# Two-layer block: softmax attention, gated delta rule, and routed mixture of experts

A Trainium2 kernel in raw Bass, and a series of changes to it. Each change is traced through the code, then its result is given.

The kernel runs 256 tokens of width 1024 through an attention layer and a gated delta rule layer, each followed by a routed mixture of experts and layer norms. Each engine has its own instruction stream, and named semaphores with explicit counts order the streams. The sync engine streams weights through a ring of six slots, the tensor engine transposes `x` into PSUM and multiplies, the scalar engine evacuates banks and computes exponentials, and the vector engine does most of the elementwise work. Most intermediate buffers are views at fixed kilobyte offsets of one `arena`, so one set of bytes serves several phases. In the delta rule phase the heads are processed in two halves of four, and each half builds a triangular inverse in `triT` level by level.

## The inputs

The reference program's inputs, by name, type and shape:

~~~text
x: float32 [1, 256, 1024]
ab_w_in: float32 [1, 1024, 3072]
ab_w_out: float32 [1, 1024, 1024]
gdn_w_in: float32 [1, 1024, 6176]
gdn_conv_w: float32 [1, 4, 4096]
gdn_a_log: float32 [1, 16]
gdn_dt_bias: float32 [1, 16]
gdn_norm_g: float32 [1, 128]
gdn_w_out: float32 [1, 2048, 1024]
mix_ln_g: float32 [2, 1024]
mix_ln_b: float32 [2, 1024]
router_w: float32 [1024, 32]
router_bias: float32 [32]
moe_w1: float32 [2, 32, 1024, 512]
moe_w3: float32 [2, 32, 1024, 512]
moe_w2: float32 [2, 32, 512, 1024]
ffn_ln_g: float32 [2, 1024]
ffn_ln_b: float32 [2, 1024]
~~~

## The kernel

This version passes the check below. Parts that the changes do not touch are left out, as marked.

~~~python
from contextlib import ExitStack
import numpy as np
import concourse.bass as bass
from concourse import mybir
F32 = mybir.dt.float32
BF16 = mybir.dt.bfloat16
I32 = mybir.dt.int32
U32 = mybir.dt.uint32
U8 = mybir.dt.uint8
ALU = mybir.AluOpType
ACT = mybir.ActivationFunctionType
AX = mybir.AxisListType.X
P = 128
D = 1024
SEQ = 256
NT = SEQ // P
DJ = D // P
HALF = 512
ALPHA = (2.0 * 2) ** 0.25
LN_EPS = 1e-5
NEG = -1e30
DH = 64
HEADS = 16
PAIRS = HEADS // 2
ATT_SCALE = DH ** -0.5
GH = 8
C = 64
NC_ = SEQ // C
GD = 128
GDN_SCALE = GD ** -0.5
NORM_EPS = 1e-6
TAPS = 4
QKV_CH = 4096
Z_BANKS = (0, 1, 4, 5)
ROW_BANKS = (0, 4)
LEVELS = 6
NE = 32
NG = 4
EG = NE // NG
FF = 512
CAP = 64
PASSES = SEQ // CAP
NIT = PASSES * NE
OWN_HEAD, OWN_STEP = 7, 7
RING = 6
UNIT_ATT = 0
UNIT_MOE0 = UNIT_ATT + 8
UNIT_GDN = UNIT_MOE0 + 3 * NE
UNIT_MOE1 = UNIT_GDN + 16
UNITS = UNIT_MOE1 + 3 * NE
COLS = {}
# ... lines 52 to 56 left out
N_CONST = _at
# ... lines 58 to 60 left out
    def put(name, value):
        a, w = COLS[name]
        out[:, a:a + w] = value
# ... lines 64 to 85 left out
    def __init__(self, eng, sem):
        self.eng, self.sem, self.n, self.loop = eng, sem, 0, None
    def __call__(self, ins):
        ins.then_inc(self.sem, 1)
        self.n += 1
    def wait(self):
        self.eng.wait_ge(self.sem, self.n if self.loop is None else self.loop + self.n)
    def link(self, ins):
        self(ins)
        self.wait()
def build(nc, a, out):
    with ExitStack() as ctx:
        def sb(name, shape, dt=F32):
            return ctx.enter_context(nc.sbuf_tensor(name, shape, dt))
        def sem(name):
            return ctx.enter_context(nc.semaphore(name))
# ... lines 102 to 117 left out
        psum = [ctx.enter_context(nc.psum_tensor(f"bank{i}", [P, HALF], F32)) for i in range(8)]
        def k(name):
            at, w = COLS[name]
            return const[:, at:at + w]
        ident = k("ident")
        def area(kb, shape, dt=F32, size=4):
            n = int(np.prod(shape)) * size // 4
            at = int(kb * 256)
            v = arena[:, at:at + n]
            if dt != F32:
                v = v.bitcast(dt)
            if len(shape) == 1:
                return v
            names = "abcde"[:len(shape)]
            sizes = {n_: s for n_, s in zip(names[1:], shape[1:])}
            return v.rearrange(f"p ({' '.join(names)}) -> p {' '.join(names)}", **sizes)
# ... lines 134 to 159 left out
        def scratch(shape, dt=F32):
            nonlocal route_at
            n = int(np.prod(shape)) // (2 if dt == BF16 else 1)
            view = area(route_at / 256, shape, dt, 2 if dt == BF16 else 4)
            route_at += n
            return view
# ... lines 166 to 170 left out
        i8 = scratch([NT, 8], U32)
        goh = scratch([NT, NG])
        t32 = scratch([NT, NE])
        ing = scratch([NT, EG])
        loh = scratch([NT, 2, EG])
        pair = scratch([NT, EG])
        both = scratch([NT, NE])
        both_b = scratch([NT, NE], BF16)
        gs = scratch([NT])
        cnt = scratch([1])
        gq = area(0, [2, GH, SEQ])
        vtok = area(16, [NC_, GH, GD])
        ktok = area(32, [NC_, 4, GD])
        nlt = area(32, [4, NC_, P])
        tri = area(40, [4, NC_, P])
        ty = area(48, [4, NC_, P])
        triT = area(56, [4, NC_, P])
        att = area(64, [4, NC_, P])
        xc = area(32, [2, 2, TAPS - 1 + SEQ])
        cv = area(37, [2, 2, SEQ])
        ce = area(41, [2, 2, SEQ])
        vT = area(68, [2, NC_, 2, C])
        rn = area(49, [2, 2, SEQ])
        sq = area(64, [2, 2, SEQ])
        gT = area(53, [5, SEQ])
        state = y[:, 0, :].rearrange("p (h d) -> p h d", h=8)
        vnew = area(40, [2, GD])
        vdec = area(41, [2, GD])
        rres = area(42, [2, GD])
        oq = area(43, [2, GD])
        goT = area(0, [2 * GH, SEQ])
        zt = area(40, [4, HALF])
        gcol = sb("gcol", [P, 8, NC_ * GH])
        sdec = sb("sdec", [P, GH, NC_, 2])
        cw = sb("cw", [P, P])
        cw_in = area(58, [P])
        wba = area(59, [DJ, 48])
        ab = area(61, [8])
        norm_g = sb("norm_g", [P, GD])
        gcT = sb("gcT", [16, SEQ])
        flag = sb("flag", [P, 2, 2], I32)
        const_in, small_in, x_in, ln_in, gdn_in, out_done = (sem(n) for n in ("const_in", "small_in", "x_in", "ln_in", "gdn_in", "out_done"))
        slot_full = [sem(f"slot_full{i}") for i in range(RING)]
        init = sem("init")
        own_act, own_dve = sem("own_act"), sem("own_dve")
        x_ready = sem("x_ready")
        xT_ps, xT_sb = sem("xT_ps"), sem("xT_sb")
        y_sb, var_sb, rstd_sb = sem("y_sb"), sem("var_sb"), sem("rstd_sb")
        mix_ps = sem("mix_ps")
# ... lines 220 to 224 left out
        part_act, left_sb, xs_sb, flag_sb = sem("part_act"), sem("left_sb"), sem("xs_sb"), sem("flag_sb")
        cw_ps, cw_sb = sem("cw_ps"), sem("cw_sb")
        ba_ps, ba_exp, ba_ab, ba_sp, gc_sb, col_ps, col_sb, col_exp = (
            sem(n) for n in ("ba_ps", "ba_exp", "ba_ab", "ba_sp", "gc_sb", "col_ps", "col_sb", "col_exp"))
        cv_ps, xc_sb, cv_sb, ce_sb, si_sb, sq_sb, ss_ps, qk_sb, vt_ps, vt_sb = (
            sem(n) for n in ("cv_ps", "xc_sb", "cv_sb", "ce_sb", "si_sb", "sq_sb", "ss_ps", "qk_sb", "vt_ps", "vt_sb"))
        row_ps, dm_sb, dt_sb, kk_ps, kk_sb = (sem(n) for n in ("row_ps", "dm_sb", "dt_sb", "kk_ps", "kk_sb"))
        ly_ps, ly_sb, tl_ps, tri_sb, tt_ps, tt_sb = (
            sem(n) for n in ("ly_ps", "ly_sb", "tl_ps", "tri_sb", "tt_ps", "tt_sb"))
        kt_ps, kt_sb, ks_ps, r_sb, oq_sb, tr2_ps, vn_sb, vd_sb, ao_ps, ao_sb, su_ps, st_sb = (
            sem(n) for n in ("kt_ps", "kt_sb", "ks_ps", "r_sb", "oq_sb", "tr2_ps", "vn_sb", "vd_sb", "ao_ps", "ao_sb",
                             "su_ps", "st_sb"))
        tri_init, dec_exp = sem("tri_init"), sem("dec_exp")
# ... lines 238 to 259 left out
        def moe_sems(name):
            return [sem(f"{name}_{s}") for s in ("pick", "gathered", "xe", "gpt", "w1_used", "h_ps", "sig", "hm", "hT_ps",
                                                 "hT", "y_ps", "y", "own", "scattered")]
# ... lines 263 to 267 left out
        def rows(w, cols):
            return w[:, cols].rearrange("(p j) n -> p j n", j=DJ)
        def tiles(w, cols):
            return w[:, cols].rearrange("(c p) n -> p c n", p=P)
        def expert_parts(layer, e):
            w1 = a["moe_w1"][layer, bass.ds(e, 1)].rearrange("a (p j) f -> (a p) j f", j=DJ)
            w3 = a["moe_w3"][layer, bass.ds(e, 1)].rearrange("a (p j) f -> (a p) j f", j=DJ)
            w2 = a["moe_w2"][layer, bass.ds(e, 1)].rearrange("a (h p c) n -> (a p) h (c n)", h=2, c=2)
            return w1, w3, w2
        def w2_view(slot):
            return ring[:, slot].rearrange("p (h q) n -> p h (q n)", h=2).rearrange("p h (c n) -> p h c n", c=2)
        @block.sync
        def _(sp):
# ... lines 281 to 294 left out
            def load(u, src):
                if u >= RING:
                    sp.wait_ge(*consumed(u - RING))
                sp.dma_start(ring[:, u % RING], src).then_inc(slot_full[u % RING], 16)
            def part(m, slot):
                dst = ring[:, slot]
                return dst.rearrange("p (h q) n -> p h (q n)", h=2) if m == 2 else dst
# ... lines 302 to 332 left out
            sp.dma_start(x[:], a["x"].rearrange("b (t p) d -> p (b t) d", p=P)).then_inc(x_in, 16)
            sp.dma_start(const[:], a["const"]).then_inc(const_in, 16)
            for g in range(2):
                for w in range(3):
# ... lines 337 to 352 left out
            sp.wait_ge(out_done, 16 * NT)
        @block.gpsimd
        def _(pool):
            def load_ln(n, g, b):
                pool.dma_start(lnp[:, 0], g.partition_broadcast(P)).then_inc(ln_in, 16)
                pool.dma_start(lnp[:, 1], b.partition_broadcast(P)).then_inc(ln_in, 16)
            def parts(layer):
                for t in range(NT):
                    pool.wait_ge(part_act, 4 * layer + t + 1)
                    nc.gpsimd.tensor_tensor(out=res[:, t].rearrange("p (j q) -> p j q", j=DJ),
                                            in0=x[:, t].rearrange("p (q j) -> p j q", j=DJ), in1=xs[:, t, 0],
                                            op=ALU.subtract).then_inc(left_sb, 1)
                for t in range(NT):
                    pool.wait_ge(part_act, 4 * layer + 2 + t + 1)
                    nc.gpsimd.tensor_tensor(out=xs[:, t, 2], in0=res[:, t].rearrange("p (j q) -> p j q", j=DJ),
                                            in1=xs[:, t, 1], op=ALU.subtract).then_inc(xs_sb, 1)
            nc.gpsimd.memset(zeros_b[:], 0.0).then_inc(init, 1)
            nc.gpsimd.memset(flag[:], 0).then_inc(init, 1)
            nc.gpsimd.memset(eps[:], NORM_EPS).then_inc(init, 1)
            load_ln(0, a["mix_ln_g"][0], a["mix_ln_b"][0])
            pool.dma_start(levels_in, a["levels"].rearrange("p (n q) -> p n q", n=LEVELS)).then_inc(small_in, 16)
            pool.dma_start(rw[:], a["router_w"].rearrange("(p j) e -> p j e", j=DJ)).then_inc(small_in, 16)
            pool.dma_start(rbias[:], a["router_bias"].partition_broadcast(P)).then_inc(small_in, 16)
            pool.dma_start(norm_g[:], a["gdn_norm_g"][0].partition_broadcast(P)).then_inc(small_in, 16)
            pool.wait_ge(x_ready, 2)
            load_ln(1, a["ffn_ln_g"][0], a["ffn_ln_b"][0])
            parts(0)
            pool.wait_ge(x_ready, 4)
            pool.dma_start(cw_in, a["gdn_conv_w"][0].rearrange("w (c p) -> (w c) p", p=P)).then_inc(gdn_in, 16)
            nc.gpsimd.memset(wba, 0.0).then_inc(init, 1)
            pool.wait_ge(init, 4)
            for i, at in enumerate((0, 32)):
                src = a["gdn_w_in"][0][:, QKV_CH + 2048 + 16 * i:QKV_CH + 2048 + 16 * (i + 1)]
                pool.dma_start(wba[:, :, at:at + 16], src.rearrange("(p j) n -> p j n", j=DJ)).then_inc(gdn_in, 16)
            pool.dma_start(ab[32:48, 0:1], a["gdn_dt_bias"].rearrange("o h -> h o")).then_inc(gdn_in, 16)
            pool.dma_start(ab[32:48, 1:2], a["gdn_a_log"].rearrange("o h -> h o")).then_inc(gdn_in, 16)
            for n in range(2):
                nc.gpsimd.memset(xc[:, n, :, 0:TAPS - 1], 0.0).then_inc(init, 1)
            pool.wait_ge(const_in, 16)
            pool.wait_ge(col_ps, 1)
            pool.wait_ge(cw_ps, 1)
            for h in range(GH):
                if h == 4:
                    pool.wait_ge(tr2_ps, 16)
                nc.gpsimd.tensor_copy(triT[:, h % 4], ident.unsqueeze(1).to_broadcast([P, NC_, P])).then_inc(init, 1)
            pool.wait_ge(tl_ps, 2 * (LEVELS - 1) * 4)
            load_ln(2, a["mix_ln_g"][1], a["mix_ln_b"][1])
            pool.wait_ge(x_ready, 6)
            load_ln(3, a["ffn_ln_g"][1], a["ffn_ln_b"][1])
            parts(1)
        @block.tensor
        def _(pe):
            mm, transpose = nc.tensor.matmul, nc.tensor.transpose
            zeros_row = zeros_b[:].unsqueeze(1).to_broadcast([P, 4, P])
            def slot_ready(u):
                pe.wait_ge(slot_full[u % RING], 16 * (u // RING + 1))
            def transpose_x(n):
                for t in range(NT):
                    if n:
                        pe.wait_ge(x_ready, 2 * (n - 1) + 1 + t)
                        pe.wait_ge(mix_ps, 4 * n)
                        pe.wait_ge(y_sb, 2 * n)
                    for b in range(4):
                        for jj in range(2):
                            j = 2 * b + jj
                            last = transpose(psum[b][:, jj * SEQ + t * P:jj * SEQ + (t + 1) * P], x[:, t, j::DJ], ident)
                        if t:
                            last.then_inc(xT_ps, 1)
            def attention():
                pe.wait_ge(x_in, 16)
                pe.wait_ge(const_in, 16)
                transpose_x(0)
                pe.wait_ge(xT_sb, 4)
                order = [(0, 0), (0, 1), (0, 2), (1, 0), (1, 1), (1, 2)]
                qk = [n for n in range(6) if order[n][1] < 2]
                def project(n):
                    u = UNIT_ATT + n
                    slot_ready(u)
                    for t in range(NT):
                        if n:
                            if order[n - 1][1] < 2:
                                pe.wait_ge(rope_sb, 2 * qk.index(n - 1) + t + 1)
                            else:
                                pe.wait_ge(v_sb, 2 * (n // 3 - 1) + t + 1)
                        for j in range(DJ):
                            last = mm(psum[4 + t][:], xT[:, j, t * P:(t + 1) * P], ring[:, u % RING, j],
                                      start=(j == 0), stop=(j == DJ - 1))
                        last.then_inc(proj_ps, 1)
                def transpose_qk(n):
                    i = qk.index(n)
                    for t in range(NT):
                        pe.wait_ge(rope_sb, 2 * i + t + 1)
                        if i:
                            pe.wait_ge(qkT_sb, 2 * (i - 1) + t + 1)
                        for q in range(4):
                            last = transpose(psum[6 + t][:, q * P:(q + 1) * P], qk_tok[:, t, q * P:(q + 1) * P], ident)
                        last.then_inc(tr_ps, 1)
                for n in range(6):
                    project(n)
                    if n and order[n - 1][1] < 2:
                        transpose_qk(n - 1)
                pe.wait_ge(qkT_sb, 8)
                pe.wait_ge(v_sb, 4)
                def scores(h):
                    e, pair, bank = h % 2, h // 2, psum[h % 2]
                    if h >= 2:
                        pe.wait_ge(s_read, h - 1)
                    part = slice(e * DH, (e + 1) * DH)
                    mm(bank[:, 0:P], qkT[part, 0, pair, 0:P], qkT[part, 1, pair, 0:P], start=True, stop=True)
                    mm(bank[:, P:3 * P], qkT[part, 0, pair, P:SEQ], qkT[part, 1, pair, :],
                       start=True, stop=True).then_inc(s_ps, 1)
                def transpose_p(h):
                    pe.wait_ge(p_sb, h + 1)
                    if h >= 2:
                        pe.wait_ge(pT_sb, h - 1)
                    for q in range(3):
                        last = transpose(psum[2 + h % 2][:, q * P:(q + 1) * P], s_sb[:, h % 4, q * P:(q + 1) * P], ident)
                    last.then_inc(pT_ps, 1)
                def values(h):
                    e, pair = h % 2, h // 2
                    pe.wait_ge(pT_sb, h + 1)
                    if pair >= 2:
                        pe.wait_ge(oT_sb, pair - 1)
                    o = psum[4 + pair % 2][e * DH:(e + 1) * DH]
                    col = slice(h * DH, (h + 1) * DH)
                    mm(o[:, 0:SEQ], vtk[:, 0, col], pT[:, h % 2, 0:SEQ], start=True, stop=False)
                    mm(o[:, P:SEQ], vtk[:, 1, col], pT[:, h % 2, SEQ:3 * P], start=False, stop=True).then_inc(o_ps, 1)
# ... lines 480 to 496 left out
            def router(layer):
                pe.wait_ge(small_in, 64)
                transpose_x(1 + 2 * layer)
                pe.wait_ge(xT_sb, 4 * (2 + 2 * layer))
                for j in range(DJ):
                    last = mm(psum[4][0:NE, 0:SEQ], rw[:, j], xT[:, j], start=(j == 0), stop=(j == DJ - 1))
                last.then_inc(lgT_ps, 1)
                pe.wait_ge(init, 2)
                for b in range(4):
                    mm(psum[b][:], zeros_b[:], zeros_row, start=True, stop=False)
                pe.wait_ge(lgT_sb, layer + 1)
                for t in range(NT):
                    last = transpose(psum[5][:, t * NE:(t + 1) * NE], lgT[0:NE, t * P:(t + 1) * P], ident[0:NE, 0:NE])
                last.then_inc(lg_ps, 1)
                pe.wait_ge(a_sb, layer + 1)
# ... lines 512 to 517 left out
            def gather(s, b, wait):
                pe.wait_ge(s.pick, wait + s.g)
                for j in range(DJ):
                    for t in range(NT):
                        for part in range(3):
                            mm(psum[4][:, j * CAP:(j + 1) * CAP], xs[:, t, part, j], pick[:, b, t],
                               start=(t == 0 and part == 0), stop=(t == NT - 1 and part == 2))
                for t in range(NT):
                    last = transpose(psum[5][:, t * P:(t + 1) * P],
                                     gpick[:, b, t].rearrange("p d s -> p (d s)"), ident)
                last.then_inc(s.gathered, 1)
            def scatter(s, b, wait):
                pe.wait_ge(s.y, wait + s.g)
                pe.wait_ge(s.gpt, wait + s.z)
                for t in range(NT):
                    for h in range(2):
                        part = slice(h * CAP, (h + 1) * CAP)
                        last = mm(psum[2 * h + t][:], gpT[part, b, t], y_e[part], start=False, stop=False,
                                  skip_group_check=True)
                return last
            def experts(s, fulls, steps, first):
                gather(s, 0, 1)
                with pe.Fori(0, steps // 2) as i:
                    for b in range(2):
# ... lines 542 to 556 left out
                        for c in range(2):
                            last = transpose(psum[6][:, c * P:(c + 1) * P], hm[:, c], ident)
                        last.then_inc(s.hT_ps, 1)
                        gather(s, 1 - b, n + 2)
# ... lines 561 to 563 left out
                        for g in range(2):
                            for c in range(2):
                                for h in range(2):
                                    last = mm(psum[7][h * CAP:(h + 1) * CAP], hT[:, c, g],
                                              w2[:, g, c, h * HALF:(h + 1) * HALF],
                                              start=(g == 0 and c == 0), stop=(g == 1 and c == 1))
                        last.then_inc(s.y_ps, 1)
                scatter(s, 1, steps + 1).then_inc(s.scattered, 1)
# ... lines 572 to 581 left out
                with pe.Else():
                    pe.nop()
                for b in (0, 2, 1, 3):
                    mm(psum[b][:], zeros_b[:], zeros_row, start=False, stop=True).then_inc(mix_ps, 1)
            def gdn():
                transpose_x(2)
                pe.wait_ge(gdn_in, 80)
                transpose(psum[7][:, 0:P], cw_in, ident).then_inc(cw_ps, 1)
                pe.wait_ge(xT_sb, 12)
                for j in range(DJ):
                    last = mm(psum[3][0:48, 0:SEQ], wba[:, j], xT[:, j], start=(j == 0), stop=(j == DJ - 1))
                last.then_inc(ba_ps, 1)
                def project(n):
                    if n >= 2:
                        pe.wait_ge(xc_sb, n - 1)
                    for i in range(2):
                        ch = 2 * n + i
                        u = UNIT_GDN + ch // 4
                        if ch % 4 == 0:
                            slot_ready(u)
                        for j in range(DJ):
                            last = mm(psum[n % 2][:, i * SEQ:(i + 1) * SEQ],
                                      ring[:, u % RING, j, (ch % 4) * P:(ch % 4 + 1) * P], xT[:, j],
                                      start=(j == 0), stop=(j == DJ - 1))
                    last.then_inc(cv_ps, 1)
                def squares(m):
                    pe.wait_ge(sq_sb, m + 1)
                    if m >= 2:
                        pe.wait_ge(ss_sb, m // 2 * 2)
                    mm(psum[2 + 2 * (m % 2)][:], k("ones"), sq[:, m % 2].rearrange("p a b -> p (a b)"), start=True,
                       stop=True).then_inc(ss_ps, 1)
                def v_tokens(m):
                    h = m - 8
                    pe.wait_ge(si_sb, m + 1)
                    if h >= 2:
                        pe.wait_ge(vt_sb, h - 1)
                    for c in range(NC_):
                        last = transpose(psum[6 + m % 2][:, c * P:(c + 1) * P], vT[:, m % 2, c].rearrange("p e i -> p (e i)"), ident)
                    last.then_inc(vt_ps, 1)
                def decay_rows(half):
                    for n in range(4):
                        h = 4 * half + n
                        bank = psum[ROW_BANKS[half] + n][:].rearrange("p (c e i) -> p c e i", c=NC_, e=2)
                        for e in range(2):
                            last = mm(bank[:, :, e], ident[0:16, 2 * h + e:2 * h + e + 1].to_broadcast([16, P]),
                                      gcT[:], start=True, stop=True)
                        last.then_inc(row_ps, 1)
                for n in range(18):
                    if n < 16:
                        project(n)
                    if n == 16:
                        pe.wait_ge(xc_sb, 16)
                        pe.wait_ge(ss_sb, 8)
                        pe.wait_ge(col_sb, 1)
                        decay_rows(0)
                    if 3 <= n < 11:
                        squares(n - 3)
                    if n >= 10:
                        v_tokens(n - 2)
                    if n == 4:
                        pe.wait_ge(gc_sb, 1)
                        for w in range(2):
                            src = gT[0:16, 2] if w else gcT[:]
                            for c in range(NC_):
                                for e in range(2):
                                    last = mm(psum[3][e * C:(e + 1) * C, (w * NC_ + c) * GH:(w * NC_ + c + 1) * GH],
                                              src[:, c * C:(c + 1) * C], ident[0:16, e:16:2], start=True, stop=True)
                        last.then_inc(col_ps, 1)
                pe.wait_ge(qk_sb, 8)
                pe.wait_ge(vt_sb, 8)
                for half in range(2):
                    hs = range(4 * half, 4 * half + 4)
# ... lines 654 to 656 left out
                    for h in hs:
                        for g in range(2):
# ... lines 659 to 662 left out
                            for cc in range(2):
                                c = 2 * g + cc
                                src = gq[:, :, h, c * C:(c + 1) * C].unsqueeze(2).to_broadcast([P, 2, 2, C])
                                for e in range(2):
                                    last = mm(bank[e * C:(e + 1) * C, cc * 2 * P:(cc + 1) * 2 * P],
                                              gq[:, 1, h, c * C:(c + 1) * C], src, start=True, stop=True)
                            last.then_inc(kk_ps, 1)
                    for n in range(4):
                        pe.wait_ge(tri_init, 4 * half + n + 1)
                        for c in range(NC_):
                            last = transpose(psum[n][:, c * P:(c + 1) * P], triT[:, n, c], ident)
                        last.then_inc(tt_ps, 1)
                    for lv in range(1, LEVELS):
# ... lines 676 to 681 left out
                        for n in range(4):
                            g = (half * (LEVELS - 1) + lv - 1) * 4 + n
                            pe.wait_ge(ly_sb, g + 1)
                            for c in range(NC_):
                                left, right = (ty, triT) if lv == LEVELS - 1 else (triT, ty)
                                last = mm(psum[4 + n][:, c * P:(c + 1) * P], left[:, n, c], right[:, n, c], start=True,
                                          stop=True)
                            last.then_inc(tl_ps, 1)
                        if lv < LEVELS - 1:
                            for n in range(4):
                                g = (half * (LEVELS - 1) + lv - 1) * 4 + n
                                pe.wait_ge(tri_sb, g + 1)
                                for c in range(NC_):
                                    last = transpose(psum[n][:, c * P:(c + 1) * P], tri[:, n, c], ident)
                                last.then_inc(tt_ps, 1)
                    if half == 0:
                        pe.wait_ge(tri_sb, (LEVELS - 1) * 4)
                        decay_rows(1)
                    for n in range(4):
                        for c in range(NC_):
                            for e in range(2):
                                last = mm(psum[n][e * C:(e + 1) * C, c * P:(c + 1) * P],
                                          gq[:, 1, 4 * half + n, c * C:(c + 1) * C], ident, start=True, stop=True)
                        last.then_inc(kt_ps, 1)
                    pe.wait_ge(kt_sb, 4 * half + 4)
                    pe.wait_ge(tri_sb, (half + 1) * (LEVELS - 1) * 4)
                    def read_state(g):
                        c, n = g // 4, g % 4
                        h = 4 * half + n
                        G = half * 16 + g
# ... lines 712 to 723 left out
                    def solve(g):
                        c, n = g // 4, g % 4
                        G = half * 16 + g
                        if c:
                            pe.wait_ge(r_sb, G + 1)
                        if g >= 2:
                            pe.wait_ge(vd_sb, G - 1)
                            pe.wait_ge(vn_sb, G - 1)
                        rhs = rres[:, g % 2] if c else vtok[:, 0, 4 * half + n]
                        mm(psum[2 + g % 2][:, 0:P], triT[:, n, c], rhs, start=True, stop=True).then_inc(tr2_ps, 1)
                    def finish(g):
                        c, n = g // 4, g % 4
                        G = half * 16 + g
# ... lines 737 to 788 left out
            def gated_transpose(i):
                zz, cp = i // 2, i % 2
                pe.wait_ge(og_sb, i + 1)
                if i >= 2:
                    pe.wait_ge(gt_sb, i - 1)
                for hh in range(2):
                    for cc in range(2):
                        last = transpose(psum[2 + i % 2][:, (2 * hh + cc) * P:(2 * hh + cc + 1) * P],
                                         vtok[:, 2 * cp + cc, 2 * zz + hh], ident)
                last.then_inc(gt_ps, 1)
# ... lines 799 to 803 left out
        def _(act):
            do = nc.scalar.activation
            own = Own(act, own_act)
            def copy(o, i, **kw):
                return do(o, i, ACT.Copy, **kw)
            def inverse_root(n):
                for t in range(NT):
                    var, r = spread[:, t, 0:1], spread[:, t, 1:2]
                    act.wait_ge(var_sb, 2 * n + t + 1)
                    own.link(do(r, var, ACT.Ln))
                    do(r, r, ACT.Exp, scale=-0.5).then_inc(rstd_sb, 1)
            def evacuate_xT(n):
                for b in range(4):
                    act.wait_ge(xT_ps, 4 * n + b + 1)
                    copy(xT[:, 2 * b:2 * b + 2], psum[b][:].rearrange("p (j t) -> p j t", j=2)).then_inc(xT_sb, 1)
            def attention():
                evacuate_xT(0)
                def evacuate_qkT(i):
                    g, w = i // 2, i % 2
                    for t in range(NT):
                        act.wait_ge(tr_ps, 2 * i + t + 1)
                        copy(qkT[:, w, 4 * g:4 * g + 4, t * P:(t + 1) * P],
                             psum[6 + t][:].rearrange("p (q t) -> p q t", q=4)).then_inc(qkT_sb, 1)
# ... lines 827 to 861 left out
                def experts(s, steps):
                    act.wait_ge(s.gathered, 1 + s.g)
                    copy(xeT.rearrange("p j s -> p (j s)"), psum[4][:]).then_inc(s.xe, 1)
                    with act.Fori(0, steps) as n:
                        act.wait_ge(s.h_ps, n + (1 + s.e))
                        do(eh, psum[5][:, 0:SEQ], ACT.Tanh, scale=0.5).then_inc(s.sig, 1)
                        act.wait_ge(s.hT_ps, n + (1 + s.e))
                        copy(hT.rearrange("p c g s -> p (c g s)"), psum[6][:, 0:SEQ]).then_inc(s.hT, 1)
                        act.wait_ge(s.gathered, n + (2 + s.g))
                        copy(xeT.rearrange("p j s -> p (j s)"), psum[4][:]).then_inc(s.xe, 1)
# ... lines 872 to 878 left out
            def gdn():
                evacuate_xT(2)
                act.wait_ge(cw_ps, 1)
                copy(cw[:], psum[7][:, 0:P]).then_inc(cw_sb, 1)
                act.wait_ge(ba_ps, 1)
                do(gT[0:16, 4], psum[3][0:16, 0:SEQ], ACT.Exp, scale=-1.0).then_inc(ba_exp, 1)
                do(ab[32:48, 2:3], ab[32:48, 1:2], ACT.Exp).then_inc(ba_exp, 1)
# ... lines 886 to 888 left out
                for n in range(18):
                    if n < 16:
# ... lines 891 to 893 left out
                        else:
                            act.wait_ge(init, 6)
                        copy(xc[:, n % 2, :, TAPS - 1:], psum[n % 2][:].rearrange("p (i t) -> p i t", i=2)
                             ).then_inc(xc_sb, 1)
# ... lines 898 to 927 left out
                def decays(half):
                    for n in range(4):
                        h = 4 * half + n
                        rowv = psum[ROW_BANKS[half] + n][:].rearrange("p (c e i) -> p c e i", c=NC_, e=2)
                        act.wait_ge(dm_sb, h + 1)
                        do(sdec[:, h], rowv[:, :, :, C - 1], ACT.Exp).then_inc(dt_sb, 1)
                        do(ty[:, n], ty[:, n], ACT.Exp).then_inc(dt_sb, 1)
                    dec = gcol[:, 5].rearrange("p (c h) -> p c h", h=GH)[:, :, 4 * half:4 * half + 4]
                    do(dec, dec, ACT.Exp).then_inc(dec_exp, 1)
                decays(0)
                for half in range(2):
# ... lines 939 to 951 left out
                    for g in range(17):
                        G = half * 16 + g
                        c, n = g // 4, g % 4
                        u = c * GH + 4 * half + n
                        if g >= 1:
# ... lines 957 to 959 left out
                            u = c * GH + 4 * half + n
                            act.wait_ge(tr2_ps, G1 + 1)
                            if g1 >= 2:
                                act.wait_ge(ao_ps, G1 - 1)
# ... lines 964 to 1008 left out
        def _(dve):
# ... lines 1010 to 1012 left out
                def gained(t):
                    own(v.scalar_tensor_tensor(out=y[:, t], in0=y[:, t], scalar=mv[:, t, 0:1], in1=lnp[:, 0],
                                               op0=ALU.subtract, op1=ALU.mult))
                def scaled(t):
                    var, r, w = (spread[:, t, i:i + 1] for i in range(3))
                    dve.wait_ge(rstd_sb, 2 * n + t + 1)
                    own.link(v.tensor_tensor(out=w, in0=r, in1=r, op=ALU.mult))
                    own.link(v.tensor_tensor(out=w, in0=w, in1=var, op=ALU.mult))
                    own.link(v.tensor_scalar(out=w, in0=w, scalar1=-0.5, scalar2=1.5, op0=ALU.mult, op1=ALU.add))
                    own.link(v.tensor_tensor(out=r, in0=r, in1=w, op=ALU.mult))
                    v.scalar_tensor_tensor(out=x[:, t], in0=y[:, t], scalar=r, in1=lnp[:, 1], op0=ALU.mult,
                                           op1=ALU.add).then_inc(x_ready, 1)
# ... lines 1025 to 1048 left out
            def attention():
                dve.wait_ge(const_in, 16)
                cos = k("cos").rearrange("p (t a h d) -> p t a h d", t=NT, a=1, h=1)
                sin = k("sin").rearrange("p (t a h d) -> p t a h d", t=NT, a=1, h=1)
# ... lines 1053 to 1102 left out
            def route(layer):
                iota = k("iota")
                def over(view, n, at):
                    view = view.unsqueeze(at)
                    shape = list(view.shape)
                    shape[at] = n
                    return view.to_broadcast(shape)
# ... lines 1110 to 1157 left out
                for q in range(PASSES):
                    own(v.tensor_scalar(out=pos[:, :, q * NE:(q + 1) * NE], in0=t32, scalar1=-1.0 - q * CAP,
                                        scalar2=None, op0=ALU.add))
                dve.wait_ge(init, 2)
                v.tensor_copy(flag[:, layer, 0:1], cnt).then_inc(flag_sb, 1)
                own.wait()
# ... lines 1164 to 1166 left out
                def picks(n, b):
                    for t in range(NT):
                        at = pos[:, t, bass.ds(n + base, 1)]
                        o2(v.tensor_scalar(out=pick[:, b, t], in0=k("iota"), scalar1=at, scalar2=None, op0=ALU.is_equal))
                        ins = v.tensor_scalar(out=gpick[:, b, t], in0=k("iota").unsqueeze(1).to_broadcast([P, 2, CAP]),
                                              scalar1=at, scalar2=gate[:, t, bass.ds(n + base, 1)],
                                              op0=ALU.is_equal, op1=ALU.mult)
                        o2(ins)
                    o2.wait()
                    dve.sem_inc(s.pick, 1)
# ... lines 1177 to 1216 left out
            def gdn():
                dve.wait_ge(ba_ps, 1)
                dve.wait_ge(gdn_in, 80)
                hi = slice(32, 48)
                own.link(v.tensor_scalar(out=gT[hi, 0], in0=psum[3][hi, 0:SEQ], scalar1=ab[hi, 0:1], scalar2=None,
# ... lines 1222 to 1239 left out
                for n in range(18):
# ... lines 1241 to 1257 left out
                    if 1 <= n <= 16:
# ... lines 1259 to 1265 left out
                        else:
                            if m >= 10:
                                dve.wait_ge(vt_ps, m - 9)
                            for e in range(2):
                                own(v.scalar_tensor_tensor(out=vT[:, b, :, e], scalar=1.0,
                                                           in0=ce[:, b, e].rearrange("p (c i) -> p c i", c=NC_),
                                                           in1=cv[:, b, e].rearrange("p (c i) -> p c i", c=NC_),
                                                           op0=ALU.add, op1=ALU.mult))
                            own.wait()
                            dve.sem_inc(si_sb, 1)
                    if 5 <= n < 13 and n % 2:
                        for m in (n - 5, n - 4):
                            dve.wait_ge(ss_sb, m + 1)
# ... lines 1279 to 1281 left out
                    if n == 4:
                        dve.wait_ge(col_ps, 1)
                        own.link(v.tensor_copy(gcol[:, 0:2].rearrange("p w u -> p (w u)"), psum[3][:, 0:64]))
                        dve.sem_inc(col_sb, 1)
# ... lines 1286 to 1291 left out
                def decays(half):
                    for n in range(4):
# ... lines 1294 to 1298 left out
                        for c in range(NC_):
                            u = c * GH + h
                            own(v.scalar_tensor_tensor(out=ty[:, n, c], in0=bank[:, c * P:(c + 1) * P],
                                                       scalar=gcol[:, 0, u:u + 1], in1=k("decay_mask"),
                                                       op0=ALU.subtract, op1=ALU.add))
                        rowv = bank[:].rearrange("p (c e i) -> p c e i", c=NC_, e=2)
                        for e in range(2):
                            part = slice(e * C, (e + 1) * C)
                            own(v.tensor_tensor(out=gcol[part, 5].rearrange("p (c h) -> p c h", h=GH)[:, :, h],
                                                in0=rowv[part, :, e, C - 1],
                                                in1=gcol[part, 0].rearrange("p (c h) -> p c h", h=GH)[:, :, h],
                                                op=ALU.subtract))
                        own.wait()
                        dve.sem_inc(dm_sb, 1)
                decays(0)
                for half in range(2):
                    if half:
                        dve.wait_ge(ao_sb, 16)
                    for n in range(4):
                        h = 4 * half + n
                        dve.wait_ge(dt_sb, 2 * h + 2)
                        for g in range(2):
                            dve.wait_ge(kk_ps, 2 * h + g + 1)
                            bank = psum[4 + (2 * h + g) % 4]
                            for cc in range(2):
                                c = 2 * g + cc
                                u = c * GH + h
                                own(v.scalar_tensor_tensor(out=att[:, n, c], in0=ty[:, n, c], scalar=GDN_SCALE,
                                                           in1=bank[:, cc * 2 * P:(cc * 2 + 1) * P], op0=ALU.mult,
                                                           op1=ALU.mult))
                                own(v.scalar_tensor_tensor(out=nlt[:, n, c], in0=ty[:, n, c],
                                                           scalar=gcol[:, 6, u:u + 1],
                                                           in1=bank[:, (cc * 2 + 1) * P:(cc * 2 + 2) * P], op0=ALU.mult,
                                                           op1=ALU.mult))
                            own.wait()
                            dve.sem_inc(kk_sb, 1)
                        dve.wait_ge(init, 7 + h)
                        v.copy_predicated(triT[:, n], levels[:, 0].unsqueeze(1).to_broadcast([P, NC_, P]),
                                          nlt[:, n]).then_inc(tri_init, 1)
                    for lv in range(1, LEVELS):
                        for n in range(4):
                            dve.wait_ge(tl_ps, (half * (LEVELS - 1) + lv - 1) * 4 + n + 1)
                            dst = triT if lv == LEVELS - 1 else tri
                            v.copy_predicated(dst[:, n], levels[:, lv].unsqueeze(1).to_broadcast([P, NC_, P]),
                                              psum[4 + n][:].rearrange("p (c i) -> p c i", c=NC_)).then_inc(tri_sb, 1)
                    if half == 0:
                        decays(1)
                    dve.wait_ge(dec_exp, half + 1)
                    own.link(v.memset(state, 0.0))
                    for g in range(18):
                        if g < 16 and g // 4:
                            c, n = g // 4, g % 4
                            u = c * GH + 4 * half + n
                            dve.wait_ge(ks_ps, half * 12 + g - 4 + 1)
                            if g >= 2:
                                dve.wait_ge(tr2_ps, half * 16 + g - 1)
                            v.scalar_tensor_tensor(out=rres[:, g % 2], in0=psum[g % 2][:, P:2 * P],
                                                   scalar=gcol[:, 4, u:u + 1], in1=vtok[:, c, 4 * half + n],
# ... lines 1357 to 1359 left out
                        if 1 <= g <= 16:
                            g1 = g - 1
                            c, n = g1 // 4, g1 % 4
                            u = c * GH + 4 * half + n
                            dve.wait_ge(vn_sb, half * 16 + g1 + 1)
                            if c < NC_ - 1:
# ... lines 1366 to 1392 left out
                for i in range(8):
# ... lines 1394 to 1396 left out
                    for cc in range(2):
                        for hh in range(2):
                            c, h = 2 * cp + cc, 2 * zz + hh
                            u = c * GH + h
                            own(v.scalar_tensor_tensor(out=vtok[:, c, h], in0=vtok[:, c, h], scalar=gcol[:, 7, u:u + 1],
                                                       in1=norm_g[:], op0=ALU.mult, op1=ALU.mult))
# ... lines 1403 to 1413 left out
_INPUTS = ("x", "ab_w_in", "ab_w_out", "gdn_w_in", "gdn_conv_w", "gdn_a_log", "gdn_dt_bias", "gdn_norm_g", "gdn_w_out",
           "mix_ln_g", "mix_ln_b", "router_w", "router_bias", "moe_w1", "moe_w3", "moe_w2", "ffn_ln_g", "ffn_ln_b")
def kernel(**inputs):
# ... lines 1417 to 1422 left out
    aps = {name: nc.dram_tensor(f"in_{name}", v.shape, mybir.dt.from_np(v.dtype), kind="ExternalInput").ap()
           for name, v in arrays.items()}
    out = nc.dram_tensor("out", (1, SEQ, D), F32, kind="ExternalOutput").ap()
# ... lines 1426 to 1429 left out
~~~

## The check

Each version is built for the chip and then run in the instruction-level simulator with its race detector on. The run must end, and the outputs must be finite and agree with the reference within bounds. A version can fail by a data race (a PSUM bank conflict among them), a semaphore race, a deadlock, NaN or inf, wrong values, a read of memory that it has not written, or a refusal by the build. The simulator fills memory that was never written with NaN and refuses most reads of bytes that still belong to an earlier tile.

## Change 1, to the kernel above

~~~diff
--- before.py
+++ after.py
@@ -189,7 +189,7 @@
         xc = area(32, [2, 2, TAPS - 1 + SEQ])
         cv = area(37, [2, 2, SEQ])
         ce = area(41, [2, 2, SEQ])
-        vT = area(68, [2, NC_, 2, C])
+        vT = area(45, [2, NC_, 2, C])
         rn = area(49, [2, 2, SEQ])
         sq = area(64, [2, 2, SEQ])
         gT = area(53, [5, SEQ])
@@ -388,13 +388,6 @@
             pool.dma_start(ab[32:48, 1:2], a["gdn_a_log"].rearrange("o h -> h o")).then_inc(gdn_in, 16)
             for n in range(2):
                 nc.gpsimd.memset(xc[:, n, :, 0:TAPS - 1], 0.0).then_inc(init, 1)
-            pool.wait_ge(const_in, 16)
-            pool.wait_ge(col_ps, 1)
-            pool.wait_ge(cw_ps, 1)
-            for h in range(GH):
-                if h == 4:
-                    pool.wait_ge(tr2_ps, 16)
-                nc.gpsimd.tensor_copy(triT[:, h % 4], ident.unsqueeze(1).to_broadcast([P, NC_, P])).then_inc(init, 1)
             pool.wait_ge(tl_ps, 2 * (LEVELS - 1) * 4)
             load_ln(2, a["mix_ln_g"][1], a["mix_ln_b"][1])
             pool.wait_ge(x_ready, 6)
@@ -1332,7 +1325,7 @@
                                                            op1=ALU.mult))
                             own.wait()
                             dve.sem_inc(kk_sb, 1)
-                        dve.wait_ge(init, 7 + h)
+                        own.link(v.tensor_copy(triT[:, n], ident.unsqueeze(1).to_broadcast([P, NC_, P])))
                         v.copy_predicated(triT[:, n], levels[:, 0].unsqueeze(1).to_broadcast([P, NC_, P]),
                                           nlt[:, n]).then_inc(tri_init, 1)
                     for lv in range(1, LEVELS):
~~~

The change moves `vT` from 68 to 45 in the arena, and replaces Pool's identity copies into `triT`, with their `init` increments and waits, by a linked `v.tensor_copy` on the vector engine. Two things are to be checked: whether the last `v_tokens` reads of `vT` end before `decays(0)` writes `ty`, and whether earlier readers of the bytes of `triT` finish before each copy.

`vT` at 45 holds 1024 fp32 words per partition, kilobytes 45 to 49, and `ty` begins at 48. One block of either view is 128 words, so `vT[:, 1, 2]` and `ty[:, 0, 0]` are the same bytes. The tensor engine issues `decay_rows(0)` in trip 16, ahead of `v_tokens(14)`. `v_tokens(15)`, which reads `vT[:, 1]` once `si_sb` is 16, comes in trip 17.

The vector engine's loop wait `dve.wait_ge(vt_ps, m - 9)` reaches 6 at m = 15, which covers the reads through `v_tokens(13)`. After the sixteenth `si_sb` increment it goes on to `decays(0)`, whose input rows are announced by `row_ps`. Those row products precede `v_tokens(15)`, so their count proves nothing about its reads. The write of `ty[:, 0, 0]` and the transpose of `vT[:, 1, 2]` are unordered, which is a data race.

For `triT`, `cw_in` and `wba` are read before `ba_ps` rises, and `gdn` opens with `dve.wait_ge(ba_ps, 1)`. The scalar engine's work on `gT` and `ab`, which lie there too, precedes its `decays(0)`, whose exponentials `dve.wait_ge(dt_sb, 2 * h + 2)` counts. In half 1 the `kk_ps` wait follows all of half 0's products. That place holds.

Verdict: it fails with a data race.

Result: the version failed with a data race.

~~~text
RaceCondition: Single-core race (core 0)
READ(arena) without proper synchronization with prior op WRITE(arena) which is DVE instruction #677, but this READ is only synchronized with DVE instructions through #676.
Prior Instruction I-6131 : DVE TensorScalarPtr wait:S[row_ps]>=1 out=[dt.float32@arena_set+12288:[[18432, 128], [1, 128]]] in=[dt.float32@bank0_set:[[512, 128], [1, 128]], dt.float32@gcol_set:[[256, 128], [1, 1]], dt.float32@const_set+1344:[[1472, 128], [1, 128]]] op0=AluOpType.subtract reverse0=False op1=AluOpType.add reverse1=False apply_transpose=False is_tensor_scalar_addr=False is_scalar_tensor_tensor=True is_tensor_tensor_scan=False negate_second_output=False  update:S[own_dve]++1
[cut]
~~~

## Change 2, to the kernel above

~~~diff
--- before.py
+++ after.py
@@ -388,13 +388,6 @@
             pool.dma_start(ab[32:48, 1:2], a["gdn_a_log"].rearrange("o h -> h o")).then_inc(gdn_in, 16)
             for n in range(2):
                 nc.gpsimd.memset(xc[:, n, :, 0:TAPS - 1], 0.0).then_inc(init, 1)
-            pool.wait_ge(const_in, 16)
-            pool.wait_ge(col_ps, 1)
-            pool.wait_ge(cw_ps, 1)
-            for h in range(GH):
-                if h == 4:
-                    pool.wait_ge(tr2_ps, 16)
-                nc.gpsimd.tensor_copy(triT[:, h % 4], ident.unsqueeze(1).to_broadcast([P, NC_, P])).then_inc(init, 1)
             pool.wait_ge(tl_ps, 2 * (LEVELS - 1) * 4)
             load_ln(2, a["mix_ln_g"][1], a["mix_ln_b"][1])
             pool.wait_ge(x_ready, 6)
@@ -1332,7 +1325,7 @@
                                                            op1=ALU.mult))
                             own.wait()
                             dve.sem_inc(kk_sb, 1)
-                        dve.wait_ge(init, 7 + h)
+                        own.link(v.tensor_copy(triT[:, n], ident.unsqueeze(1).to_broadcast([P, NC_, P])))
                         v.copy_predicated(triT[:, n], levels[:, 0].unsqueeze(1).to_broadcast([P, NC_, P]),
                                           nlt[:, n]).then_inc(tri_init, 1)
                     for lv in range(1, LEVELS):
~~~

The change removes Pool's identity copies into `triT`, with their waits and `init` increments, and has the vector engine make each copy, linked, just before its `copy_predicated`. Two things are to be checked: whether every earlier reader of the bytes of `triT`, in both halves, is finished when the copy is issued, and whether every remaining wait on `init` can still be met.

`triT` spans kilobytes 56 to 64, earlier held by the last two rows of `gT`, `cw_in`, `wba` and `ab`. The tensor engine reads `cw_in` and `wba` before it raises `ba_ps`, and the vector engine's `gdn` opens with `dve.wait_ge(ba_ps, 1)`. The scalar engine's work on `gT` and `ab` precedes its `decays(0)` in a strict FIFO, and `dve.wait_ge(dt_sb, 2 * h + 2)` counts exponentials of `decays(0)`. The vector engine's own counted work is closed by `own.wait()`.

In half 1 the earlier readers are half 0's transposes, level products and `solve`, all on the tensor engine. Before the copy for h = 4 the vector engine waits for `kk_ps` at 9 and 10, raised in the second trip of `for half in range(2)`. The Trainium skill's TensorE page states that matmuls complete in program order, so those readers are finished. `own.link` completes the copy before `copy_predicated`, and `tri_init` then releases the tensor engine.

`init` still receives six increments: three early memsets, `wba`, and two for `xc`. The printed waits on it ask for 2, 4 and 6, so each is met.

Verdict: it passes the check.

Result: the version passed the check.

## Change 3, to the kernel above

~~~diff
--- before.py
+++ after.py
@@ -422,7 +422,6 @@
                 pe.wait_ge(x_in, 16)
                 pe.wait_ge(const_in, 16)
                 transpose_x(0)
-                pe.wait_ge(xT_sb, 4)
                 order = [(0, 0), (0, 1), (0, 2), (1, 0), (1, 1), (1, 2)]
                 qk = [n for n in range(6) if order[n][1] < 2]
                 def project(n):
@@ -435,6 +434,8 @@
                             else:
                                 pe.wait_ge(v_sb, 2 * (n // 3 - 1) + t + 1)
                         for j in range(DJ):
+                            if n == 0:
+                                pe.wait_ge(xT_sb, j // 2 + 1)
                             last = mm(psum[4 + t][:], xT[:, j, t * P:(t + 1) * P], ring[:, u % RING, j],
                                       start=(j == 0), stop=(j == DJ - 1))
                         last.then_inc(proj_ps, 1)
~~~

The change drops the wait for `xT_sb` at 4 after `transpose_x(0)` in `attention` and waits instead, in `project(0)`, for `j // 2 + 1` before each product. Two things are to be checked: whether `xT_sb` at that count means that `xT[:, j]` is written for both token tiles, and whether `psum[0]` to `psum[3]` are evacuated before the tensor engine writes them again.

`transpose_x(0)` runs t = 0 over all four banks and then t = 1, and `last.then_inc(xT_ps, 1)` fires only for t = 1. Matmuls complete in program order, so `xT_ps` at b + 1 means that `psum[b]` holds both token tiles. The scalar engine waits for that count, copies the whole bank into `xT[:, 2 * b:2 * b + 2]` and raises `xT_sb` to b + 1. Product j needs bank `j // 2`, and the new wait asks for `j // 2 + 1`. For t = 1 the same counts are already reached. All transposes are issued before the first of these waits, so no circle forms.

`project` writes `psum[4 + t]` and `transpose_qk` writes `psum[6 + t]`, so neither shares a bank with an `xT` evacuation still running. The next writers of the low banks are `scores` on `psum[h % 2]` and `transpose_p` on `psum[2 + h % 2]`. Both come after `project(0)`, which at j = 6 has waited for `xT_sb` at 4. All four banks have been read by then, so both orders hold.

Verdict: it passes the check.

Result: the version passed the check.
